# Modulated block: mLSTM and HGRN heads, convolutional feed-forward layer, final normalisation

A Trainium2 kernel in Tile, and a series of changes to it. Each change is traced through the code, then its result is given.

The kernel computes modulation vectors, normalises the context and latent tokens, and runs four mLSTM and four HGRN heads, whose outputs, all but the last HGRN head's, go through `mixd` in DRAM to the output projection. A gated feed-forward layer with a convolution follows, and its 22 gated chunks stay in the `Gt` tiles. The down projection makes two passes, `dh` = 0 and 1, each filling 512 output columns of eight token tiles in `po`. Large matrix products use operands split by `S.copy` or `S.activation` and a subtraction into a rounded part and a remainder, with three matmuls per product. The framework orders readers and writers of each tile by semaphores, and `manual_schedule` keeps the written order on the engines it names.

## The inputs

The reference program's inputs, by name, type and shape:

~~~text
x: float32 [1, 1024, 1024]
c: float32 [1, 1024]
ctx: float32 [1, 256, 1024]
c_ctx: float32 [1024]
w_mod: float32 [1, 1024, 6144]
b_mod: float32 [1, 6144]
norm1_w: float32 [1, 1024]
w_in: float32 [1, 1024, 4624]
mlstm_gate_b: float32 [1, 16]
mlstm_conv_w: float32 [1, 3, 3, 1024]
mlstm_norm_w: float32 [1, 512]
hgrn_lb_logits: float32 [2, 2, 512]
hgrn_norm_w: float32 [1, 512]
w_out: float32 [1, 1024, 1024]
norm2_w: float32 [1, 1024]
w_up: float32 [1, 1024, 5632]
ffn_conv_w: float32 [1, 3, 3, 5632]
w_down: float32 [1, 2816, 1024]
final_norm_w: float32 [1024]
~~~

## The kernel

This version passes the check below. Parts that the changes do not touch are left out, as marked.

~~~python
import itertools
import math
from contextlib import ExitStack
import concourse.bass as bass
import concourse.tile as tile
from concourse import bass_utils, mybir
from concourse._compat import with_exitstack
F32 = mybir.dt.float32
F32R = mybir.dt.float32r
I32 = mybir.dt.int32
AF = mybir.ActivationFunctionType
ALU = mybir.AluOpType
PSUM = bass.MemoryType.PSUM
DRAM = bass.MemoryType.DRAM
P = 128
D = 1024
KD = D // P
T = 1024
TC = 256
TA = T + TC
NCX = TC // P
NLT = T // P
NCH = TA // P
H = 4
GW = 64
GH = T // GW
DFF = 2816
NF = DFF // P
EPS = 1e-6
QS = 128 ** -0.5
BIG = 1e30
NLEV = 7
QF = (0, 1, 2)
MODR = (2, 4, 5, 6, 6, 6, 6, 6, 6)
HPV = 60
EV = ("VAVAV", "VAVAV")
HPM = 60
VPAIR = ((2, 4), (3, 5), (6, 9), (7, 8), (0, 1))
LOADS = "h0c0w0h1c1h2c2w1h3c3h4c4w2h5c5h6c6w3h7c7w0x0w1w2w3w0w1"
NA = 3
KS = 1
HPN = 60
HPS = 60
HPU = 20
HPD = 20
HPP = 20
LE = "VG"
NC0 = 4
VE = ("G", "V")
WARME = 7
CTXH = (4, 7)
RL, R0, R1 = 9 / 27, 16 / 27, 24 / 27
WR = 1.2
FS = (7, 8, 9)
MODS = (3, 3, 3, 2, 2, 1, 0, 0)
MODM = (1, 6, 12)
MODH = (6, 11, 16)
GF = (3, 10, 4, 4, 12, 3)
RT = 23 / 16
RTL = 35 / 16
FLIP = 4
NORMS2 = (0, 0, 0, 0, 2, 2, 2, 2)
PW = (5,)
NORMS = (0, 0, 0, 0, 2, 2, 2, 2)
SLOT = (4, 6, 8)
WARM = 4
NL = 4
NGL = 9
MOVE = ((0, 1, 2, 3), (4, 5, 6, 7))
@with_exitstack
def kernel_body(ctx: ExitStack, tc: tile.TileContext, A: dict, out: bass.AP):
    nc = tc.nc
    ms_cm = tc.manual_schedule(engines={mybir.EngineType.PE})
    ms_cm.__enter__()
    V, S, G, PE, SY = nc.vector, nc.scalar, nc.gpsimd, nc.tensor, nc.sync
    def pool(name, bufs=1, space=None, side=None):
        kw = {}
        if space is not None:
            kw["space"] = space
        if side is not None:
            kw["side"] = side
        return tc.tile_pool(name=name, bufs=bufs, **kw)
    modi = iter(range(MODR[-1], 4 * KD))
    def take(units, n):
        for _ in range(n):
            next(units, None)
    def raw(ap):
        return ap.bitcast(F32)
    cp = ctx.enter_context(pool("const"))
    dp = ctx.enter_context(pool("scratch", space=DRAM))
    wp = ctx.enter_context(pool("weights", bufs=2))
    cst = cp.tile([P, P + 96], F32, name="cst")
    SY.dma_start(out=cst, in_=A["cst"])
    ident = cst[:, 0:P]
    cols = cst[:, P:P + 72]
    cc = cst[:, P + 72:P + 88]
    gbc = cst[0:32, P + 88:P + 89]
    ones = cp.tile([P, P], F32, name="ones")
    V.memset(ones, 1.0)
# ... lines 100 to 103 left out
    hgnw = cols[:, 68:72]
    neghalf = cst[:, P + 89:P + 96]
    mod2 = cp.tile([P, 4 * KD], F32, name="mod2")
    sh2 = mod2[:, KD:2 * KD]
    a2 = mod2[:, 2 * KD:3 * KD]
    mixd = [dp.tile([P, T], F32, name=f"mixd{i}") for i in range(8)]
    gd = dp.tile([P, P], F32, name="gd")
    scd = dp.tile([1, D], F32, name="scd")
    x1d = [dp.tile([P, D], F32, name=f"x1d{i}") for i in range(NLT)]
    def split_weights(src, eng=None, big=None):
        st = wp.tile([P, 8 * P], F32, name="wst", bufs=3)
        SY.dma_start(out=st, in_=src)
        halves = []
        for i in range(2):
            hs_ = slice(i * 512, (i + 1) * 512)
            wh = wp.tile([P, 512], F32R, name="wh", bufs=4) if big is None else big[0][:, hs_]
            S.copy(wh, st[:, hs_])
            wl = wp.tile([P, 512], F32R, name="wl", bufs=4) if big is None else big[1][:, hs_]
            (eng or G).tensor_tensor(wl, st[:, hs_], raw(wh), op=ALU.subtract)
            halves.append((wh, wl))
        return halves
    hp_cm = pool("h", side="left")
    hp = hp_cm.__enter__()
    hh = [hp.tile([P, TA], F32R, name=f"hh{k}") for k in range(KD)]
    hl = [None] * KD
# ... lines 129 to 132 left out
    def pl_tile(name):
        return ps2.tile([P, T], F32, name=name, tag="pl")
    def pc_tile(name):
        return ps1.tile([P, 512], F32, name=name, tag="pc")
    def sc_tile(name):
        return psc.tile([P, 512], F32, name=name, tag="sc")
    vp_cm = pool("vml", side="left")
    vp = vp_cm.__enter__()
    vml = [None] * NCH
    def stage(name, i):
        return vp.tile([P, 2 * H * (P + 1)], F32, name=name, tag=f"vm{i}")[:, 0:T]
    def vml_pair(i):
        t_ = vp.tile([P, 2, H, P + 1], F32, name=f"vml{i}", tag=f"vm{i}")
        G.memset(t_[:, :, :, P:P + 1].rearrange("p a b c -> p (a b) c"), 1.0)
        for j in range(2):
            vml[VPAIR[i][j]] = t_[:, j]
    st_cm = ExitStack()
    act_cm = tc.manual_schedule(engines={mybir.EngineType.Activation, mybir.EngineType.SP, mybir.EngineType.DVE,
                                         mybir.EngineType.Pool})
    act_cm.__enter__()
    sp = st_cm.enter_context(pool("start", side="left"))
    sp2 = st_cm.enter_context(pool("start2", bufs=2, side="left"))
    crow = stage("crow", 2)[0:2, :]
    SY.dma_start(out=crow, in_=A["crow"])
    sel = sp.tile([P, 2], F32, name="sel")
    SY.dma_start(out=sel, in_=A["lmask0"][:, 0:2])
    sccp = sp.tile([P, KD, 32], F32, name="sccp")
    V.memset(sccp, 0.0)
    S.activation(sccp[:, :, 0:2], cc.rearrange("p (j k) -> p k j", k=KD), AF.Silu)
    scb = [vp.tile([P, D], F32, name="scl"), sp.tile([P, D], F32, name="scb")]
    xk = [hp.tile([P, TA], F32, name=f"x{k}", tag=f"hl{k + 1}")[:, TC:TA] for k in range(KD - 1)]
    xk.append(stage("x7", 0))
    hl[0] = hp.tile([P, TA], F32R, name="hl0")
    ssq = [stage(f"ssq{g}", 3 + g)[:, 0:512] for g in range(2)]
    x7g = [slice(g * 512, (g + 1) * 512) for g in range(2)]
    cbs = [pl_tile("cb") for _ in range(2)]
    for j in range(2):
        for g in range(2):
            gs = slice(g * 512, (g + 1) * 512)
            PE.matmul(cbs[j][:, gs], ident[0:2, j:j + 1].to_broadcast([2, P]), crow[:, gs], start=True, stop=True)
    warm = pc_tile("warm")
    for k in range(KD):
        SY.dma_start(out=xk[k], in_=A["xcT"][k * P:(k + 1) * P, TC:TA])
    for k in range(KD):
        for g, gs in enumerate(x7g):
            if k == 0:
                S.activation(ssq[g], xk[k][:, gs], AF.Square)
            elif k == KD - 1 or g == 0:
                w_ = gs if k == KD - 1 else slice(0, T)
                n_ = w_.stop - w_.start
                sq = sp2.tile([P, T], F32, name="sq", tag="ld", bufs=8)
                S.activation(sq[:, 0:n_], xk[k][:, w_], AF.Square)
            if k:
                V.tensor_tensor(ssq[g], ssq[g], sq[:, 0:512] if k == KD - 1 else sq[:, gs], op=ALU.add)
        if WARM <= k < WARME:
            PE.matmul(warm, ones, xk[k][:, 0:512], start=True, stop=True)
        if k in (2, 4):
            S.activation(scb[k // 2 - 1], cbs[k // 2 - 1], AF.Silu)
    b1 = sp.tile([P, KD], F32, name="b1")
    V.tensor_scalar(b1, bmod[:, 8:16], 1.0, None, op0=ALU.add)
    def row_rstd(src, m):
        ss = sc_tile("ss")
        for t in range(m):
            PE.matmul(ss[:, t:t + 1], src[:, t * P:(t + 1) * P], ones[:, 0:1], start=True, stop=True)
        ms = sp2.tile([P, 4], F32, name="ms")
        rr = sp2.tile([P, 4], F32, name="rr")
        V.tensor_scalar(ms[:, 0:m], ss[:, 0:m], 1.0 / D, EPS, op0=ALU.mult, op1=ALU.add)
        G.tensor_tensor(rr[:, 0:m], ms[:, 0:m], neghalf[:, 0:m], op=ALU.pow)
        return rr
    def row_bc(rr, m, dst):
        rb = sc_tile("rb")
        for t in range(m):
            PE.matmul(rb[:, t * P:(t + 1) * P], rr[:, t:t + 1].to_broadcast([P, P]), ident, start=True, stop=True)
        S.copy(dst, rb[:, 0:m * P])
    modw = {}
    sh1 = sp.tile([P, KD, 2], F32, name="sh")
    sc1 = sp.tile([P, KD, 2], F32, name="a1")
    modc = [(sh1[:, k, :], sc1[:, k, :]) for k in range(KD)]
    def sh_load(k):
        modw["h", k] = sp2.tile([P, KD, P], F32, name="wsh", tag="ld", bufs=8)
        SY.dma_start(out=modw["h", k], in_=A["wsh"][k].rearrange("p (a c) -> p a c", a=KD))
    def sc_load(k):
        modw["c", k] = sp2.tile([P, D], F32, name="wsc", bufs=8)
        SY.dma_start(out=modw["c", k], in_=A["wsc"][D + k * P:D + (k + 1) * P, :])
    def mod_mm(k):
        modw["p", k] = md = sc_tile("md")
        for kk in range(KD):
            j = slice(32 * (kk % 4), 32 * (kk % 4) + 32)
            PE.matmul(md[j, 0:P], sccp[:, kk, :], modw["h", k][:, kk, :], start=(kk < 4), stop=(kk >= 4))
    def mod_copy(k):
        modw["s", k] = sp2.tile([P, TC], F32, name="mds", tag="sqc")[:, 0:P]
        S.copy(modw["s", k], modw["p", k][:, 0:P])
    def mod_flip(k):
        PE.matmul(modw["p", k][:, P:P + 2], modw["s", k], sel, start=True, stop=True)
    def mod_out(k):
        V.tensor_scalar(modc[k][0], modw["p", k][:, P:P + 2], bmod[:, k:k + 1], None, op0=ALU.add)
    def mod_scale(k, j):
        aj = modc[k][1][:, j:j + 1]
        w = modw["c", k]
        V.scalar_tensor_tensor(w if j else stage("junk", 2), w, 1.0, scb[j], op0=ALU.mult, op1=ALU.mult, accum_out=aj)
        V.tensor_scalar(aj, aj, b1[:, k:k + 1], n1w[:, k:k + 1], op0=ALU.add, op1=ALU.mult)
    cx = {}
    def h_cols(k, j):
        c0, c1 = (0, TC) if j else (TC, TA)
        return cx["x"][k] if j else xk[k], hh[k][:, c0:c1]
    def h_norm(k, r_, j, eng):
        x_, _ = h_cols(k, j)
        eng.tensor_tensor(x_, x_, r_, op=ALU.mult)
    def h_scale(k, r_, cs):
        V.scalar_tensor_tensor(xk[k][:, cs], xk[k][:, cs], modc[k][1][:, 0:1], r_[:, cs], op0=ALU.mult, op1=ALU.mult)
    def h_hi(k, j):
        x_, hi = h_cols(k, j)
        sh, a1 = modc[k]
        if j == 0:
            S.activation(hi, x_, AF.Identity, bias=sh[:, 0:1])
            return
        S.activation(hi, x_, AF.Identity, bias=sh[:, j:j + 1], scale=a1[:, j:j + 1])
        S.activation(x_, x_, AF.Identity, bias=sh[:, j:j + 1], scale=a1[:, j:j + 1])
    def h_lo(k, j):
        x_, hi = h_cols(k, j)
        if hl[k] is None:
            hl[k] = hp.tile([P, TA], F32R, name=f"hl{k}")
# ... lines 255 to 259 left out
    def ctx_load():
        xc = [stage(f"xc{i}", 4 - i).rearrange("p (k t) -> p k t", k=4) for i in range(2)]
        cx["x"] = [xc[k // 4][:, k % 4, :] for k in range(KD)]
        for i in range(2):
            SY.dma_start(out=xc[i], in_=A["xcT"][4 * i * P:4 * (i + 1) * P, 0:TC].rearrange("(k p) t -> p k t", p=P))
    def ctx_square():
        cx["s"] = sp.tile([P, TC], F32, name="ssqc")
        for k in range(KD):
            x_ = cx["x"][k]
            if k == 0:
                S.activation(cx["s"], x_, AF.Square)
            else:
                sq = sp2.tile([P, TC], F32, name="sqc")
                S.activation(sq, x_, AF.Square)
                V.tensor_tensor(cx["s"], cx["s"], sq, op=ALU.add)
            yield
    def w_load(src, u):
        st = wp.tile([P, 8 * P], F32, name="wst", bufs=3)
        SY.dma_start(out=st, in_=src[u])
        return st
    def w_split(st, eng):
        hs_ = []
        for i in range(2):
            si = st[:, i * 512:(i + 1) * 512]
            wh = wp.tile([P, 512], F32R, name="wh", bufs=4)
            S.copy(wh, si)
            wl = wp.tile([P, 512], F32R, name="wl", bufs=4)
            eng.tensor_tensor(wl, si, raw(wh), op=ALU.subtract)
            hs_.append((wh, wl))
        return hs_
    def v_mm(po, toks, k, wh, wl, mid=(), ks=(0, KD - 1)):
        mid = iter(mid)
        for x, w, first, last in ((hh, wh, True, False), (hh, wl, False, False), (hl, wh, False, True)):
            if not first:
                for f in next(mid, ()):
                    f()
            for t in toks:
                PE.matmul(po[t], x[k][:, t * P:(t + 1) * P], w, start=(k == ks[0] and first), stop=(k == ks[1] and last))
    def v_out(po, t, act):
        (S.copy if act else V.tensor_copy)(vml[t][:, :, 0:P], po[t].rearrange("p (h v) -> p h v", h=H))
    def mod2_tile(i, st=False, sc=None):
        w = sp2.tile([P, D], F32, name="wsc", bufs=8) if st else wp.tile([P, D], F32, name="wst", bufs=3)
        SY.dma_start(out=w, in_=A["wmod2"][i * P:(i + 1) * P, :])
        with tc.high_priority(offset=-HPM):
            V.scalar_tensor_tensor(w, w, 1.0, scb[0] if sc is None else sc, op0=ALU.mult, op1=ALU.mult,
                                     accum_out=mod2[:, i:i + 1])
    LAT0, LAT1, CTX = range(NCX, NCX + 5), range(NCX + 5, NCH), range(NCX)
    wv = A["wvml"]
    wvs, wq = [], []
    lord = [(f, k) for f, k in zip(LOADS[::2], map(int, LOADS[1::2]))]
    def load(*upto):
        while lord:
            f, k = lord.pop(0)
            if f == "w":
                wvs.append(w_load(wv, k))
            else:
                {"h": sh_load, "c": sc_load, "x": lambda k: ctx_load()}[f](k)
            if (f, k) == upto:
                break
    def split(eng):
        wq.extend(w_split(wvs.pop(0), eng))
    rrs = [row_rstd(ssq[g], 4) for g in range(2)]
    load("w", 2)
    wgr = sp.tile([P, KD, 16], F32, name="wgr")
    wgt = sp.tile([P, KD, 32], F32R, name="wgt")
# ... lines 325 to 376 left out
    def h_ctx(ks):
        for k in ks:
            h_norm(k, cx["r"], 1, G)
            h_hi(k, 1)
            h_lo(k, 1)
    for k in range(KD):
# ... lines 383 to 385 left out
        if k == KS + 1:
            cx["r"] = sp.tile([P, TC], F32, name="rc", tag="ssqc")
# ... lines 388 to 400 left out
    gsb = sp2.tile([32, T], F32, name="gsb", tag="wsc", bufs=8)
    gsc = sp2.tile([32, TC], F32, name="gsc", tag="sqc")
    def gate_mm(outs):
        for k in range(KD):
            for x in (hh, hl):
                for o, c0, c1 in outs:
                    PE.matmul(o, wgt[:, k, :], x[k][:, c0:c1], start=(k == 0 and x is hh), stop=(k == KD - 1 and x is hl))
# ... lines 408 to 438 left out
    CMO = {"mq": 0, "mk": 4, "mo": 8, "hq": 12, "zf": 16, "zb": 20, "hg": 24}
    def two(pl):
        return pl[:, 0:512], pl[:, 512:1024]
# ... lines 442 to 453 left out
    TT = list(range(NCX, NCH)) + list(range(NCX))
    def mod2_finish():
        V.tensor_tensor(mod2, mod2, bmod[:, 16:48], op=ALU.add)
        V.scalar_tensor_tensor(a2, a2, 1.0, n2w, op0=ALU.add, op1=ALU.mult)
    def bcast_cols(dst, cols_, tiles):
        for g in range(2):
            p_ = tiles[g]
            for j in range(4):
                k = 4 * g + j
                PE.matmul(p_[:, j * P:(j + 1) * P], cols_[:, k:k + 1].to_broadcast([P, P]), ident, start=True, stop=True)
            S.copy(dst[:, g * 512:(g + 1) * 512], p_)
    def tok_round(src, rnd, eng=None, mods=None, alt=False, nxt=None):
        po = list(two(pl_tile("pv0")))
        if alt:
# ... lines 468 to 494 left out
    def vhg_round(r, nxt=None):
        return tok_round(A["wvhg"], r, eng={"G": G, "V": V}[VE[r]], mods=MODS[4 * r:4 * r + 4], alt=r == 1, nxt=nxt)
    def filler(units, flips, slots):
        acc = [0.0, 0]
        def fill(n):
            acc[0] += n
            acc[1] += 1
            if flips is not None and acc[1] in slots:
                next(flips, None)
            while acc[0] >= 1.0:
                next(units, None)
                acc[0] -= 1.0
# ... lines 507 to 522 left out
    def run(units):
        for _ in units:
            pass
    hv_cm = pool("hv", side="right")
    hv = hv_cm.__enter__()
    vhg = [hv.tile([P, 512], F32, name=f"vhg{t}") for t in range(NCH)]
    def head_norm(hs, g, work, eng):
        s8 = work.tile([P, NLT], F32, name="s8", tag="s8")
        r8 = work.tile([P, NLT], F32, name="r8", tag="r8")
        g4 = slice(4 * g, 4 * g + 4)
        for c in range(4 * g, 4 * g + 4):
            sq = work.tile([P, P], F32, name="junk", tag="junk")
# ... lines 535 to 547 left out
    lbl = cp.tile([P, 2, 2, H], F32, name="lbl")
    lb = cp.tile([P, 2, H], F32, name="lb")
    lbm = cp.tile([P, 2, H], F32, name="lbm")
# ... lines 551 to 559 left out
    with ExitStack() as es:
# ... lines 561 to 563 left out
        mmask = ml.tile([P, 2, P], F32, name="mmask")
        SY.dma_start(out=mmask, in_=A["mmask"].rearrange("p (a b) -> p a b", a=2))
        convw = ml.tile([P, 8, 9], F32, name="convw")
# ... lines 567 to 580 left out
        U = ml.tile([P, 2, 16, H], F32, name="U")
        LF = ml.tile([P, 2, 16, H], F32, name="LF")
        BL = ml.tile([P, 2, 16, H], F32, name="BL")
        M = ml.tile([P, 2, 16, H], F32, name="M")
        MN = ml.tile([P, 2, 16, H], F32, name="MN")
        EM = ml.tile([P, 2, 16, H], F32, name="EM")
        WS = ml.tile([P, 2, 16, H], F32, name="WS")
        DEC = ml.tile([P, 2, 16, H], F32, name="DEC")
        def flat(t):
            return t.rearrange("p a b c -> p (a b c)")
        orders = [list(range(NCH)), [1, 0] + list(range(NCH - 1, 1, -1))]
        def gate_math(units):
            gw = ml4.tile([P, 8, P], F32, name="gw", tag="w4")
            gw2 = ml4.tile([P, 8, P], F32, name="gw2", tag="w4")
# ... lines 595 to 601 left out
            F = gw[:, 0, 0:80].rearrange("p (a b c) -> p a b c", a=2, b=NCH)
# ... lines 603 to 619 left out
            B = gw[:, 2, :]
# ... lines 621 to 629 left out
            def rev(tl):
                return bass.AP(tl.tensor, tl[64:128, P - 1:P].offset, [[tl.ap[0][0], 64], [-1, P]])
# ... lines 632 to 639 left out
            MX = gw[:, 6, :].rearrange("p (a b c) -> p a b c", a=2, b=16)
# ... lines 641 to 671 left out
        gdv = gd.rearrange("(x h) t -> h x t", h=H)
        def conv_img(acc, src, wcol, kset=None):
            a3 = acc.rearrange("p (r c) -> p r c", c=GW)
            s3 = src.rearrange("p (r c) -> p r c", c=GW)
            S.activation(acc, src, AF.Copy, scale=wcol(4))
            yield
            for dy in (0, -1, 1):
                for dx in (-1, 0, 1):
# ... lines 680 to 685 left out
                    V.scalar_tensor_tensor(
                        a3[:, r0:r1, c0:c1], s3[:, r0 + dy:r1 + dy, c0 + dx:c1 + dx],
                        wcol((dy + 1) * 3 + dx + 1), a3[:, r0:r1, c0:c1], op0=ALU.mult, op1=ALU.add)
        def conv_row(acc, src, n, wcol):
            S.activation(acc, src, AF.Copy, scale=wcol(4))
            V.scalar_tensor_tensor(acc[:, 1:n], src[:, 0:n - 1], wcol(3), acc[:, 1:n], op0=ALU.mult, op1=ALU.add)
            V.scalar_tensor_tensor(acc[:, 0:n - 1], src[:, 1:n], wcol(5), acc[:, 0:n - 1], op0=ALU.mult, op1=ALU.add)
# ... lines 693 to 717 left out
        def ml_k(h, pl, pc, st):
            kt = ml.tile([P, TA], F32, name="mkt", bufs=2)
# ... lines 720 to 724 left out
            sk = ml4.tile([P, T], F32, name="msk", tag="w4")
            skc = mlw.tile([P, TC], F32, name="mskc")
# ... lines 727 to 731 left out
        def ml_q(h, pl, pc, st):
            qt = ml.tile([P, T], F32, name="mqt")
# ... lines 734 to 736 left out
            sq = ml4.tile([P, T], F32, name="msq", tag="w4")
# ... lines 738 to 740 left out
        def ml_o(h, pl, pc, st):
            sg = ml.tile([P, T], F32, name="sg") if h % 2 == 0 else vp.tile([P, T], F32, name="sg", tag="scl")
            S.activation(sg, pl, AF.Sigmoid)
            st["o"] = sg
            yield
        def ml_prep(h, qt):
            Wt = []
            Qs = []
            for d in range(2):
                g4 = ml4.tile([P, NLT, P], F32, name="g4", tag="w4")
                SY.dma_start(out=g4, in_=gdv[h, d * 16 + NCX:d * 16 + NCH, :].partition_broadcast(P))
                w4 = ml4.tile([P, NLT, P], F32, name="w4t", tag="w4")
# ... lines 753 to 761 left out
        def ml_scan(h, cur, fill, rate, pre):
            kt, qt = cur["k"], cur["q"]
            ktok = ml.tile([P, NCH, P], F32, name="ktok")
# ... lines 765 to 772 left out
            def update(*a):
                with tc.high_priority(offset=HPU):
                    return update_(*a)
            def update_(d, Cst, c, first, eng=None):
                kw = mlw.tile([P, P], F32, name="kw")
# ... lines 778 to 780 left out
                Cn = mlw.tile([P, P + 1], F32, name="Cst", bufs=3)
# ... lines 782 to 786 left out
            def lead(d):
                Cs = []
                for i in range(NCX + 1):
                    Cs.append(update(d, Cs[-1] if Cs else None, orders[d][i], i == 0, V if LE[d] == "V" else G))
                    fill(rate)
                return Cs
# ... lines 793 to 806 left out
            hs = ml4.tile([P, NLT, P], F32, name="hs", tag="w4")
            for d in range(2):
# ... lines 809 to 812 left out
                for grp in groups:
# ... lines 814 to 827 left out
                    dn = mlw.tile([P, 3, 1], F32, name="dn")
# ... lines 829 to 844 left out
        def ml_flip(h, hs, sg):
            for g in range(2):
                head_flip(hs, g, mlnw[:, h:h + 1], sg, True)
                yield
            SY.dma_start(out=mixd[h], in_=sg)
        units, cur = ml_units(0)
        def busy(units, n):
            for j, _u in enumerate(units):
                if n == 3 and j in MODM:
                    mod2_tile(next(modi))
                work(n)
                yield
# ... lines 857 to 872 left out
            def fill(n):
                base(n)
                work(WR)
# ... lines 876 to 893 left out
    with ExitStack() as es:
        hg = es.enter_context(pool("hg", side="right"))
        hg2 = es.enter_context(pool("hg2", bufs=2, side="right"))
        zf32 = hg.tile([1, P], F32, name="zf32")
        V.memset(zf32, 0.0)
        zr = hg.tile([1, P], F32R, name="zr")
        V.tensor_copy(zr, zf32)
        lmask = hg.tile([P, 5, 32], I32, name="lmask")
        SY.dma_start(out=lmask, in_=A["lmask"].rearrange("p (a b) -> p a b", a=5))
        lmask0 = hg.tile([P, 32], F32, name="lmask0")
        SY.dma_start(out=lmask0, in_=A["lmask0"])
        def q_evac(st, pls):
            QQ = hg2.tile([P, 2, T], F32, name="QQ")
            for g in range(2):
                gs = slice(g * 512, (g + 1) * 512)
                S.activation(QQ[:, 0, gs], pls[g], AF.Sigmoid)
                V.scalar_tensor_tensor(QQ[:, 0, gs], pls[g], QS, QQ[:, 0, gs], op0=ALU.mult, op1=ALU.mult)
            st["q"] = QQ
# ... lines 912 to 926 left out
            def units():
                yield from qu
                zu, zst = zz_units(h, hold[0])
                st.update(zst)
                for _u in zu:
                    st.update(zst)
                    yield
            return units(), st
        def hg_gates(h, st, KK, FF, d):
            for X, sgn in ((FF, 1.0), (KK, -1.0)):
                for (c0, c1, src) in ((0, TC, st[d][0]), (TC, TA, st[d][1])):
                    S.activation(X[:, d, c0:c1], src, AF.Sigmoid, scale=sgn)
                if sgn > 0:
                    G.tensor_scalar(X[:, d, :], X[:, d, :], lbm[:, d, h:h + 1], lb[:, d, h:h + 1], op0=ALU.mult, op1=ALU.add)
                else:
                    V.tensor_scalar(X[:, d, :], X[:, d, :], lbm[:, d, h:h + 1], None, op0=ALU.mult)
        HB = 32
        kgrp = ((0, TC + T // 2), (TC + T // 2, TA))
        def qview(QQ, ci, o, n, Bl):
            return bass.AP(QQ.tensor, QQ.offset + ci * P + o,
                           [list(QQ.ap[0]), [2 * Bl, n // (2 * Bl)], [T + Bl, 2], [1, Bl]])
        lefts = []
        def hg_scan(h, KK, FF, QQ, fill, RT, done):
            Ad = hg.tile([P, NLT, HB], F32, name="Ad")
            Tps = [None, None]
            for l in range(-1, NLEV):
                Bl = 1 << max(l, 0)
                for g in range(2):
# ... lines 955 to 957 left out
                    if l < 5:
                        ks = slice(TC + g * 512, TC + (g + 1) * 512)
                        X = hg2.tile([P, 512], F32, name="X")
# ... lines 961 to 1013 left out
            tot = hg2.tile([P, 2, NCH], F32, name="tot")
            V.tensor_copy(tot, FF.rearrange("p d (c b) -> p d c b", b=P)[:, :, :, 0])
            At = hg.tile([P, NLT, P], F32, name="At")
# ... lines 1017 to 1021 left out
            SS = hg.tile([P, 2, NLT, P], F32, name="SS")
# ... lines 1023 to 1025 left out
            for g in range(3):
# ... lines 1027 to 1029 left out
                for d in range(2):
# ... lines 1031 to 1034 left out
                    KT = hg2.tile([P, 4, P], F32, name="KT")
# ... lines 1036 to 1042 left out
                for d in range(2):
# ... lines 1044 to 1049 left out
                    for jj, i in enumerate(idx):
                        c, nxt = orders[d][i], orders[d][i + 1]
                        dst = SS[:, d, nxt - NCX, :] if nxt >= NCX else hg2.tile([P, P], F32, name="S0")
# ... lines 1053 to 1060 left out
        def hg_out(h, QQ, At, SS, mid=iter(())):
            vs = slice(h * P, (h + 1) * P)
            hs = hg.tile([P, NLT, P], F32, name="hs")
# ... lines 1064 to 1076 left out
        def hg_flip(h, hs):
            mo = hg.tile([P, T], F32, name="mo", tag="At")
            for g in range(2):
                head_flip(hs, g, hgnw[:, h:h + 1], mo, False)
                yield
            SY.dma_start(out=mixd[4 + h], in_=mo)
        def gate_units(h, sg):
            halves = split_weights(A["wcm"][CMO["hg"] + h], V)
            pl = pl_tile(f"pl_hg{h}")
            for k, _u in enumerate(inproj_mm(halves, two(pl), None)):
                if k == KD - 1:
                    S.activation(sg, pl, AF.Sigmoid)
                    V.tensor_tensor(sg, sg, pl, op=ALU.mult)
                yield
        sgs = []
        stt = nx
        sc2 = sgp.tile([P, T], F32, name="sc2", tag="sg")
        SY.dma_start(out=sc2, in_=scd.partition_broadcast(P))
        def with_mods(units, steps):
            for j, _u in enumerate(units):
                if j in steps:
                    for i in itertools.islice(modi, 1):
                        mod2_tile(i, sc=sc2)
                yield
        hs = None
        for h in range(H):
            KK = hg.tile([P, 2, TA], F32, name="KK")
            FF = hg.tile([P, 2, TA], F32, name="FF")
# ... lines 1105 to 1108 left out
            QQ = stt["q"]
# ... lines 1110 to 1112 left out
            else:
# ... lines 1114 to 1116 left out
                for i in range(H):
                    sgs.append(sgp.tile([P, T], F32, name="sg") if i < 3 else hg2.tile([P, T], F32, name="sg3", tag="QQ"))
# ... lines 1119 to 1123 left out
            def done():
                for _ in units:
                    pass
                if h == H - 1:
                    hp_cm.__exit__(None, None, None)
                    opp_cm = pool("op", side="left")
                    lefts.append((opp_cm, opp_cm.__enter__()))
# ... lines 1131 to 1135 left out
        def mix_split(k, src):
            a_ = opp.tile([P, T], F32R, name=f"mh{k}")
            S.copy(a_, src)
            b_ = opp.tile([P, T], F32R, name=f"ml{k}")
            V.tensor_tensor(b_, src, raw(a_), op=ALU.subtract)
            mh[k], mlo[k] = a_, b_
        def mix_load(k):
            st = opp.tile([P, T], F32, name="mst", bufs=2)
            SY.dma_start(out=st, in_=mixd[k])
            if k >= 4:
                G.tensor_tensor(sgs[k - 4], sgs[k - 4], st, op=ALU.mult)
            mix_split(k, sgs[k - 4] if k >= 4 else st)
        def wout_halves(k, wide=False, eng=V):
            big = [opp.tile([P, T], F32R, name="wbig", tag="mst", bufs=2) for _ in range(2)] if wide else None
            return split_weights(A["wout"][k * P:(k + 1) * P, :], eng, big)
        def out_k(accs, k, halves):
            for t, po in accs.items():
                ts_ = slice(t * P, (t + 1) * P)
                for pi, (x, wi) in enumerate(((mh, 0), (mh, 1), (mlo, 0))):
                    for g in range(2):
                        PE.matmul(po[g], x[k][:, ts_], halves[g][wi],
                                  start=(k == 0 and pi == 0), stop=(k == KD - 1 and pi == 2))
        def out_acc(grp):
            accs = {}
            for t in grp[0:2]:
                pl = pl_tile("po")
                accs[t] = [pl[:, 0:512], pl[:, 512:1024], pl]
            for t in grp[2:]:
                accs[t] = [sc_tile("po"), sc_tile("po"), None]
            return accs
        accs = out_acc((0, 1, 2))
        pts = [None, None]
        def out_first():
# ... lines 1169 to 1172 left out
            for k in range(KD):
# ... lines 1174 to 1189 left out
                if k == FLIP + 2:
                    g1bc = opp.tile([P, D], F32, name="g1bc")
# ... lines 1192 to 1206 left out
    h2h = [h2p.tile([P, T], F32R, name=f"h2h{k}") for k in range(KD)]
    h2l = [h2p.tile([P, T], F32R, name=f"h2l{k}") for k in range(KD)]
    with ExitStack() as es:
        o2 = es.enter_context(pool("o2", bufs=2, side="right"))
        def out_x1(accs):
            x1s = {}
            for t, po in accs.items():
                x1 = o2.tile([P, D], F32, name="x1", bufs=3)
# ... lines 1215 to 1222 left out
        def out_norm(x1s, eng):
            prev = None
            for t, x1 in list(x1s.items()) + [(None, None)]:
                if t is not None:
                    xt = o2.tile([P, D], F32, name="xt", bufs=5)
# ... lines 1228 to 1230 left out
                    s1 = o2.tile([P, 2], F32, name="s1", bufs=4)
# ... lines 1232 to 1241 left out
        def norm_t(xn, tps):
# ... lines 1243 to 1246 left out
            for k0 in range(0, KD, per):
# ... lines 1248 to 1252 left out
                for k in range(k0, k0 + per):
                    tv = tb[:, (k - k0) * n:(k - k0 + 1) * n]
                    S.activation(h2h[k][:, ts_], tv, AF.Identity, bias=sh2[:, k:k + 1], scale=a2[:, k:k + 1])
                    tmp = o2.tile([P, 384], F32, name="ntmp")
# ... lines 1257 to 1296 left out
        for ct in (0, NF):
            halves = wq.pop(0)
            pl = pl_tile("pu")
            up_half(pl, halves, 0)
            early.append((pl, halves))
        next(chain)
        for _ in norms:
            pass
        for pl, halves in early:
            up_half(pl, halves, 1)
    opp_cm.__exit__(None, None, None)
    ms_cm.__exit__(None, None, None)
    ps_cm.close()
    psb = ctx.enter_context(pool("psb", bufs=2, space=PSUM))
    def big_tile(i, name):
        return pl_tile(name) if i % 4 < 2 else psb.tile([P, T], F32, name=name, tag="plb")
    lo = ctx.enter_context(pool("lo", side="left"))
    low = [[lo.tile([P, T], F32R, name=f"low{i}", tag=f"L{i}") for i in range(q, 2 * KD, 2)] for q in range(2)]
    Gp = ctx.enter_context(pool("G", side="left"))
    Gt = [Gp.tile([P, T], F32, name=f"G{j}") for j in range(NGL)]
    g2bc = Gp.tile([P, D], F32, name="g2bc")
    with ExitStack() as es:
        fp = es.enter_context(pool("ff", bufs=2, side="left"))
        f1 = es.enter_context(pool("ff1", bufs=1, side="left"))
        bt = big_tile(2, "bt")
        bcast_cols(g2bc, mod2[:, 3 * KD:4 * KD], (bt[:, 0:512], bt[:, 512:1024]))
        fcw = f1.tile([P, 2 * NF, 9], F32, name="fcw")
        SY.dma_start(out=fcw, in_=A["ffcw"].rearrange("p (a b) -> p a b", b=9))
        def up(ct):
# ... lines 1326 to 1332 left out
            return pl
        def conv2(acc, src, wcol):
            a3 = acc.rearrange("p (r c) -> p r c", c=GW)
            s3 = src.rearrange("p (r c) -> p r c", c=GW)
            S.activation(acc, src, AF.Copy, scale=wcol(4))
            for dy in (0, -1, 1):
                for dx in (-1, 0, 1):
                    if dy == 0 and dx == 0:
                        continue
                    r0, r1 = max(0, -dy), GH - max(0, dy)
# ... lines 1343 to 1347 left out
        def g_pool(j):
            return Gp if j < NGL else Gr
        def down_ops(c, dh, kind):
            if c % 2 == 0:
                st = wp.tile([P, 2, 512], F32, name="wst", bufs=3)
                SY.dma_start(out=st, in_=A["wdown"][dh, c // 2].rearrange("p (a b) -> p a b", a=2))
                pst["s"] = st
                if kind == 2:
                    pst["w"] = [g_pool(c - NF + NL + i).tile([P, 2, 512], F32R, name="wd", tag=f"G{c - NF + NL + i}")
                                for i in range(2)]
            src = pst["s"][:, c % 2, :]
            if kind == 2:
                wh, wl = [w[:, c % 2, :] for w in pst["w"]]
                gh, gl = [g_pool(j).tile([P, T], F32R, name="gd", tag=f"G{j}")
                          for j in range(NL + 2 * (c - NF + NL), NL + 2 * (c - NF + NL) + 2)]
            else:
                wh = wp.tile([P, 512], F32R, name="wh", bufs=4)
                wl = wp.tile([P, 512], F32R, name="wl", bufs=4)
                if kind:
                    gh, gl = [lo.tile([P, T], F32R, name="gd", tag=f"L{2 * (c % 2) + i}") for i in range(2)]
                else:
                    gh = Gr.tile([P, T], F32R, name="gh")
                    gl = Gr.tile([P, T], F32R, name="gl")
            S.copy(wh, src)
            G.tensor_tensor(wl, src, raw(wh), op=ALU.subtract)
            S.copy(gh, Gt[c])
            (G if dh == 0 and c < 3 else V).tensor_tensor(gl, Gt[c], raw(gh), op=ALU.subtract)
            return gh, gl, wh, wl
        def up_src(ct, last):
            pl = up(ct)
            if not last:
                return pl
            src = fp.tile([P, T], F32, name="src", tag="cb")
            S.copy(src, pl)
            return src
        for j in range(NF):
# ... lines 1384 to 1387 left out
            if j == len(MOVE) + 1:
                h2h[:], h2l[:] = low
                h2_cm.__exit__(None, None, None)
                Gr = ctx.enter_context(pool("Gr", side="right"))
                Gt.extend(Gr.tile([P, T], F32, name=f"G{i}") for i in range(NGL, NF))
# ... lines 1393 to 1398 left out
            cb = fp.tile([P, T], F32, name="cb", tag="cb")
            conv2(cb, pl, lambda i: fcw[:, NF + j, i:i + 1])
            G.tensor_tensor(Gt[j], Gt[j], cb, op=ALU.mult)
    dn_ = ctx.enter_context(pool("dn", bufs=2, side="right"))
    d1 = ctx.enter_context(pool("d1", bufs=1, side="right"))
    fnw = d1.tile([P, D], F32, name="fnw")
    SY.dma_start(out=fnw, in_=A["fnw"].partition_broadcast(P))
    ms_cm = tc.manual_schedule(engines={mybir.EngineType.PE})
    ms_cm.__enter__()
    ys = [lo.tile([P, D], F32, name=f"y{t}", tag=f"L{4 + t}") for t in range(NLT)]
    s0 = d1.tile([P, NLT, 2], F32, name="s0")
    pre = [pre0]
    for dh in range(2):
        ds_ = slice(dh * 512, (dh + 1) * 512)
        pp = [big_tile(i, "pd") for i in range(NLT // 2)]
        po = [pp[t % 4][:, (t // 4) * 512:(t // 4 + 1) * 512] for t in range(NLT)]
        def part(c, last, dh=dh):
            return down_ops(c, dh, 2 if last else 1)
        def mm(t, c, gh, gl, wh, wl):
            ts_ = slice(t * P, (t + 1) * P)
            for pi, (x, w) in enumerate(((gh, wh), (gh, wl), (gl, wh))):
                PE.matmul(po[t], x[:, ts_], w,
                          start=(c == 0 and pi == 0), stop=(c == NF - 1 and pi == 2))
        n = NF - NL * dh
        for c in range(n):
            if dh == 0 and 6 <= c < 6 + NLT:
                SY.dma_start(out=ys[c - 6], in_=x1d[c - 6])
            ops = pre.pop(0) if pre else part(c, False)
            for t in (0, 4, 1, 5, 2, 6, 3, 7):
                mm(t, c, *ops)
        rest = [part(c, True) for c in range(n, NF)]
        yt = []
        slots = itertools.cycle(range(12, 16))
        def evac(t):
            if not yt:
                pair = lo.tile([P, T], F32, name="ytmp", tag=f"L{next(slots)}")
                yt.extend((pair[:, 0:512], pair[:, 512:1024]))
            tmp = yt.pop(0)
            V.tensor_tensor(tmp, po[t], g2bc[:, ds_], op=ALU.mult)
            return tmp
        def acc(t, tmp):
            y = ys[t][:, ds_]
            V.tensor_tensor(y, y, tmp, op=ALU.add)
            sq = dn_.tile([P, 512], F32, name="fsq")
            S.activation(sq, y, AF.Square, accum_out=s0[:, t, dh:dh + 1])
            return y
        if dh == 0:
            order = (0, 4, 1, 5, 2, 6, 3, 7)
            tmps = [evac(t) for t in order]
            pre = [part(c, False, 1) for c in range(2)]
            for t, tmp in zip(order, tmps):
                y = acc(t, tmp)
                G.tensor_tensor(y, y, fnw[:, ds_], op=ALU.mult)
            continue
        def final(t, y):
            rs = dn_.tile([P, 2], F32, name="rs")
            G.tensor_tensor(rs[:, 0:1], s0[:, t, 0:1], s0[:, t, 1:2], op=ALU.add)
            G.tensor_scalar(rs[:, 0:1], rs[:, 0:1], 1.0 / D, EPS, op0=ALU.mult, op1=ALU.add)
            G.tensor_tensor(rs[:, 1:2], rs[:, 0:1], neghalf[:, 0:1], op=ALU.pow)
            S.activation(ys[t][:, 0:512], ys[t][:, 0:512], AF.Copy, scale=rs[:, 1:2])
            V.scalar_tensor_tensor(y, y, rs[:, 1:2], fnw[:, ds_], op0=ALU.mult, op1=ALU.mult)
            SY.dma_start(out=out[t * P:(t + 1) * P, :], in_=ys[t])
        ms_cm.__exit__(None, None, None)
        ms_cm = tc.manual_schedule(engines={mybir.EngineType.PE, mybir.EngineType.DVE})
        ms_cm.__enter__()
        pend = None
        for t in range(NLT):
            for i, ops in enumerate(rest):
                mm(t, n + i, *ops)
            cur = (t, acc(t, evac(t)))
            if pend is not None:
                final(*pend)
            pend = cur
        final(*pend)
    ms_cm.__exit__(None, None, None)
def host_layout(inp):
    import numpy as np
    f = np.float32
    x = np.asarray(inp["x"])[0]
    ctx = np.asarray(inp["ctx"])[0]
    w_in = np.asarray(inp["w_in"])[0]
    w_mod = np.asarray(inp["w_mod"])[0]
    b_mod = np.asarray(inp["b_mod"])[0]
    hb = 4 * 512 + 16
    colsets = []
    for base in (0, 512, 1536, hb, hb + 512, hb + 1024, hb + 2048):
        for i in range(4):
            colsets.append(w_in[:, base + i * 128: base + (i + 1) * 128])
    pack = lambda w: np.ascontiguousarray(w.reshape(KD, P, P).transpose(1, 0, 2).reshape(P, KD * P))
    tokpack = lambda w: np.ascontiguousarray(w.reshape(4, 2, P, 512).transpose(0, 2, 1, 3).reshape(4, P, 1024))
    col = lambda v: np.ascontiguousarray(v.reshape(-1, P).T)
    w_up = np.asarray(inp["w_up"])[0]
    p = np.arange(P)
    s, t = p[:, None], p[None, :]
    lm = []
    for l in range(5):
        same = (s >> (l + 1)) == (t >> (l + 1))
        opp = ((s >> l) & 1) != ((t >> l) & 1)
        lm.append((same & opp).astype(np.int32).reshape(4, 32, 4, 32)[np.arange(4), :, np.arange(4), :].reshape(P, 32))
    mm = [np.where(s <= t, -BIG, BIG).astype(f), np.where(s >= t, -BIG, BIG).astype(f)]
    tri = [(s <= t).astype(f), (s >= t).astype(f)]
    w1 = w_mod[:, :2048].reshape(KD, P, 2, KD, P)
    cwpack = lambda w, n: np.ascontiguousarray(w.reshape(9, n, P).transpose(2, 1, 0).reshape(P, n * 9))
    lbl = np.asarray(inp["hgrn_lb_logits"]).reshape(2, 2, 4, P).transpose(3, 0, 1, 2).reshape(P, 16)
    cvec = np.stack([np.asarray(inp["c"])[0], np.asarray(inp["c_ctx"])])
    return {
        "x": np.ascontiguousarray(x),
        "xcT": np.ascontiguousarray(np.concatenate([ctx, x], axis=0).T),
        "wsh": np.ascontiguousarray(w1[:, :, 0].transpose(2, 1, 0, 3).reshape(KD, P, KD * P)),
        "wsc": np.ascontiguousarray(w_mod[:, :2048].T),
        "crow": np.ascontiguousarray(cvec),
        "wmod2": np.ascontiguousarray(w_mod[:, 2048:].T),
        "cst": np.ascontiguousarray(np.concatenate([
            np.eye(P, dtype=f), col(b_mod), col(np.asarray(inp["norm1_w"])[0]), col(np.asarray(inp["norm2_w"])[0]),
            col(np.asarray(inp["mlstm_norm_w"])[0]), col(np.asarray(inp["hgrn_norm_w"])[0]),
            cvec.reshape(16, P).T, np.concatenate([np.asarray(inp["mlstm_gate_b"])[0], np.zeros(P - 16, f)])[:, None],
            np.full((P, 7), -0.5, f)],
            axis=1)),
        "wgt": np.ascontiguousarray(w_in[:, 2048:2064].reshape(KD, P, 16).transpose(1, 0, 2).reshape(P, KD * 16)),
        "wcm": np.stack([pack(np.ascontiguousarray(c)) for c in colsets]),
        "wvml": tokpack(np.ascontiguousarray(w_in[:, 1024:1536])),
        "wvhg": tokpack(np.ascontiguousarray(w_in[:, hb + 1536:hb + 2048])),
        "mlcw": cwpack(np.asarray(inp["mlstm_conv_w"])[0], 8),
        "ffcw": cwpack(np.asarray(inp["ffn_conv_w"])[0], 2 * NF),
        "lbl": np.ascontiguousarray(lbl),
        "wout": np.ascontiguousarray(np.asarray(inp["w_out"])[0]),
        "wup": np.stack([pack(np.ascontiguousarray(w_up[:, i * P:(i + 1) * P])) for i in range(2 * NF)]),
        "wdown": np.ascontiguousarray(np.asarray(inp["w_down"])[0].reshape(NF // 2, 2, P, 2, 512).transpose(3, 0, 2, 1, 4)
                                      .reshape(2, NF // 2, P, 1024)),
        "fnw": np.ascontiguousarray(np.asarray(inp["final_norm_w"])[None]),
        "tri": np.ascontiguousarray(np.concatenate(tri, axis=1)),
        "mmask": np.ascontiguousarray(np.concatenate(mm, axis=1)),
        "lmask0": np.ascontiguousarray(np.tile(np.eye(32, dtype=f), (4, 1))),
        "lmask": np.ascontiguousarray(np.concatenate(lm, axis=1)),
    }
def kernel(**inputs):
    import numpy as _np
    import concourse.bacc as _bacc
    import concourse.tile as _tile
    from concourse import mybir as _mybir
    from concourse.bass_utils import run_bass_kernel_spmd as _run
    nc = _bacc.Bacc("TRN2", target_bir_lowering=False, num_devices=1)
    arrays, args = {}, {}
    for name, a in host_layout(inputs).items():
        arrays[f"in_{name}_dram"] = a
        args[name] = nc.dram_tensor(f"in_{name}_dram", a.shape, _mybir.dt.from_np(a.dtype), kind="ExternalInput").ap()
    o = nc.dram_tensor("out_0_dram", (T, D), F32, kind="ExternalOutput").ap()
# ... lines 1546 to 1550 left out
~~~

## The check

Each version is built for the chip and then run in the instruction-level simulator with its race detector on. The run must end, and the outputs must be finite and agree with the reference within bounds. A version can fail by a data race (a PSUM bank conflict among them), a semaphore race, a deadlock, NaN or inf, wrong values, a read of memory that it has not written, or a refusal by the build. The simulator fills memory that was never written with NaN and refuses most reads of bytes that still belong to an earlier tile. Tile gives a tile its slot at its first write; tiles of one tag take their slots in the order in which the code first writes them, while other ready work may be reordered; a deadlock over slots is found when the kernel is built.

## Change 1, to the kernel above

~~~diff
--- before.py
+++ after.py
@@ -1440,7 +1440,7 @@
             y = ys[t][:, ds_]
             V.tensor_tensor(y, y, tmp, op=ALU.add)
             sq = dn_.tile([P, 512], F32, name="fsq")
-            S.activation(sq, y, AF.Square, accum_out=s0[:, t, dh:dh + 1])
+            S.activation(sq, y, AF.Square, scale=D ** -0.5, accum_out=s0[:, t, dh:dh + 1])
             return y
         if dh == 0:
             order = (0, 4, 1, 5, 2, 6, 3, 7)
~~~

The change gives the `Square` activation in `acc` a `scale` of `D ** -0.5`, so that what accumulates into `s0` is scaled, and leaves `final` as printed. Two things are to be checked: whether `sq` has no reader that needs the unscaled squares, and whether the sum taken from `s0` is divided by `D` exactly once before `EPS` is added and the power is taken.

`sq` is an `fsq` tile of `dn_` that only the `Square` activation fills. `acc` returns `y`, and `final` reads `s0`, `ys[t]`, `fnw` and `neghalf`. The scale acts on the activation's input on its way to the function, so `y` in SBUF is unchanged. The first place holds: nothing takes unscaled squares from `sq`.

The Trainium skill, page "ScalarE: Activation LUTs", gives an activation as the function of scale times input plus bias. Each element therefore yields (y · 1024^-0.5)² = y²/1024, and `s0[:, t, dh:dh + 1]` holds half of a row's sum, already divided by `D`. `final` adds the two halves and obtains the mean square m. Its next line, with `1.0 / D, EPS`, divides once more and forms m/1024 + 1e-6.

The power of -0.5 then gives about 32/√m wherever m is well above 1e-3. `S.activation(ys[t][:, 0:512], ...)` and `V.scalar_tensor_tensor(y, y, rs[:, 1:2], ...)` both multiply by it, so both halves of every output row come out about 32 times too large.

Verdict: it gives wrong values.

Result: the version gave wrong values.

~~~text
output 0 (1, 1024, 1024): relative error 3.100e+01 (under 2e-2 is asked for); farthest at (0, 782, 340): 333.77642822265625 for 10.430535316467285
~~~

## Change 2, to the kernel above

~~~diff
--- before.py
+++ after.py
@@ -1406,7 +1406,7 @@
     ms_cm = tc.manual_schedule(engines={mybir.EngineType.PE})
     ms_cm.__enter__()
     ys = [lo.tile([P, D], F32, name=f"y{t}", tag=f"L{4 + t}") for t in range(NLT)]
-    s0 = d1.tile([P, NLT, 2], F32, name="s0")
+    s0 = d1.tile([P, NLT, 4], F32, name="s0")
     pre = [pre0]
     for dh in range(2):
         ds_ = slice(dh * 512, (dh + 1) * 512)
@@ -1414,10 +1414,10 @@
         po = [pp[t % 4][:, (t // 4) * 512:(t // 4 + 1) * 512] for t in range(NLT)]
         def part(c, last, dh=dh):
             return down_ops(c, dh, 2 if last else 1)
-        def mm(t, c, gh, gl, wh, wl):
+        def mm(t, c, gh, gl, wh, wl, cs=slice(0, 512)):
             ts_ = slice(t * P, (t + 1) * P)
             for pi, (x, w) in enumerate(((gh, wh), (gh, wl), (gl, wh))):
-                PE.matmul(po[t], x[:, ts_], w,
+                PE.matmul(po[t][:, cs], x[:, ts_], w[:, cs],
                           start=(c == 0 and pi == 0), stop=(c == NF - 1 and pi == 2))
         n = NF - NL * dh
         for c in range(n):
@@ -1426,6 +1426,11 @@
             ops = pre.pop(0) if pre else part(c, False)
             for t in (0, 4, 1, 5, 2, 6, 3, 7):
                 mm(t, c, *ops)
+            if dh and c + 2 < n:
+                pre.append(part(c + 2, False))
+                take(late[0], 2)
+                if c > 3:
+                    take(late[1], 1)
         rest = [part(c, True) for c in range(n, NF)]
         yt = []
         slots = itertools.cycle(range(12, 16))
@@ -1436,31 +1441,45 @@
             tmp = yt.pop(0)
             V.tensor_tensor(tmp, po[t], g2bc[:, ds_], op=ALU.mult)
             return tmp
-        def acc(t, tmp):
+        def acc(t, tmp, dh=dh, ds_=ds_):
             y = ys[t][:, ds_]
             V.tensor_tensor(y, y, tmp, op=ALU.add)
             sq = dn_.tile([P, 512], F32, name="fsq")
-            S.activation(sq, y, AF.Square, accum_out=s0[:, t, dh:dh + 1])
+            S.activation(sq, y, AF.Square, scale=D ** -0.5, accum_out=s0[:, t, dh:dh + 1])
             return y
         if dh == 0:
             order = (0, 4, 1, 5, 2, 6, 3, 7)
+            ms_cm.__exit__(None, None, None)
+            ms_cm = tc.manual_schedule(engines={mybir.EngineType.PE, mybir.EngineType.DVE, mybir.EngineType.Activation,
+                                                mybir.EngineType.Pool})
+            ms_cm.__enter__()
+            pre = [part(0, False, 1)]
             tmps = [evac(t) for t in order]
-            pre = [part(c, False, 1) for c in range(2)]
-            for t, tmp in zip(order, tmps):
-                y = acc(t, tmp)
-                G.tensor_tensor(y, y, fnw[:, ds_], op=ALU.mult)
+            pre.append(part(1, False, 1))
+            def sums(todo, acc=acc):
+                for t, tmp in todo:
+                    acc(t, tmp)
+                    yield
+            def scaled(fs=fnw[:, ds_]):
+                for t in order:
+                    y = ys[t][:, 0:512]
+                    G.tensor_scalar(s0[:, t, 0:1], s0[:, t, 0:1], 1.0, EPS, op0=ALU.mult, op1=ALU.add)
+                    G.tensor_tensor(y, y, fs, op=ALU.mult)
+                    yield
+            late = (sums(list(zip(order, tmps))), scaled())
             continue
-        def final(t, y):
-            rs = dn_.tile([P, 2], F32, name="rs")
-            G.tensor_tensor(rs[:, 0:1], s0[:, t, 0:1], s0[:, t, 1:2], op=ALU.add)
-            G.tensor_scalar(rs[:, 0:1], rs[:, 0:1], 1.0 / D, EPS, op0=ALU.mult, op1=ALU.add)
-            G.tensor_tensor(rs[:, 1:2], rs[:, 0:1], neghalf[:, 0:1], op=ALU.pow)
-            S.activation(ys[t][:, 0:512], ys[t][:, 0:512], AF.Copy, scale=rs[:, 1:2])
-            V.scalar_tensor_tensor(y, y, rs[:, 1:2], fnw[:, ds_], op0=ALU.mult, op1=ALU.mult)
-            SY.dma_start(out=out[t * P:(t + 1) * P, :], in_=ys[t])
-        ms_cm.__exit__(None, None, None)
-        ms_cm = tc.manual_schedule(engines={mybir.EngineType.PE, mybir.EngineType.DVE})
-        ms_cm.__enter__()
+        def final(t, y, one=True):
+            G.tensor_tensor(s0[:, t, 3:4], s0[:, t, 0:1], s0[:, t, 1:2], op=ALU.add)
+            rs = dn_.tile([P, 1], F32, name="rs")
+            G.tensor_tensor(rs, s0[:, t, 3:4], neghalf[:, 0:1], op=ALU.pow)
+            S.activation(ys[t][:, 0:512], ys[t][:, 0:512], AF.Copy, scale=rs)
+            if not one:
+                S.dma_start(out=out[t * P:(t + 1) * P, 0:512], in_=ys[t][:, 0:512])
+            V.scalar_tensor_tensor(y, y, rs, fnw[:, ds_], op0=ALU.mult, op1=ALU.mult)
+            if one:
+                SY.dma_start(out=out[t * P:(t + 1) * P, :], in_=ys[t])
+            else:
+                SY.dma_start(out=out[t * P:(t + 1) * P, 512:1024], in_=y)
         pend = None
         for t in range(NLT):
             for i, ops in enumerate(rest):
@@ -1469,7 +1488,7 @@
             if pend is not None:
                 final(*pend)
             pend = cur
-        final(*pend)
+        final(*pend, False)
     ms_cm.__exit__(None, None, None)
 def host_layout(inp):
     import numpy as np
~~~

The change defers the first half's sums and `fnw` scaling into generators run during the second pass, orders four engines by hand, and reworks `final`. Two things are to be checked: whether each deferred `acc` and `scaled` step addresses first-half data and precedes that tile's `final`, and whether the written order lets every `gd`, `wh`, `wl` and `ytmp` tile get its slot.

In the second pass `n` is 22 - 4 = 18, so `c + 2 < n` holds for `c` from 0 to 15. `take(late[0], 2)` runs the eight `acc` calls by `c` = 3, and `take(late[1], 1)` runs the eight `scaled` steps at `c` = 4 to 11. The defaults `acc=acc`, `dh=dh`, `ds_=ds_` and `fs=fnw[:, ds_]` are evaluated while `dh` is 0, so these steps address columns 0 to 511 and `s0[:, t, 0:1]`, written before it is read. `final` stands after the loop. It adds two sums already divided by `D`, with `EPS` in one of them. The first place holds.

`part(c + 2, False)` takes the two `gd` tags of chunk `c` and is written after that chunk's `mm` calls, while `mm` of `c + 1` uses the other pair. At most three chunks share the four `wh` and four `wl` slots. The first pass's `ytmp` tiles on `L12` to `L15` are read for the last time by `c` = 3, before the second pass's first `evac`. The `gd` and `wd` tiles of `rest` take the slots of `Gt[0]` to `Gt[11]`, which the `part` calls of those chunks, written earlier, read last. In each case the slot's last reader is written before its next owner, so no circle forms.

Verdict: it passes the check.

Result: the version passed the check.

## Change 3, on top of change 2

~~~diff
--- before.py
+++ after.py
@@ -1414,10 +1414,10 @@
         po = [pp[t % 4][:, (t // 4) * 512:(t // 4 + 1) * 512] for t in range(NLT)]
         def part(c, last, dh=dh):
             return down_ops(c, dh, 2 if last else 1)
-        def mm(t, c, gh, gl, wh, wl, cs=slice(0, 512)):
+        def mm(t, c, gh, gl, wh, wl):
             ts_ = slice(t * P, (t + 1) * P)
             for pi, (x, w) in enumerate(((gh, wh), (gh, wl), (gl, wh))):
-                PE.matmul(po[t][:, cs], x[:, ts_], w[:, cs],
+                PE.matmul(po[t], x[:, ts_], w,
                           start=(c == 0 and pi == 0), stop=(c == NF - 1 and pi == 2))
         n = NF - NL * dh
         for c in range(n):
@@ -1441,7 +1441,7 @@
             tmp = yt.pop(0)
             V.tensor_tensor(tmp, po[t], g2bc[:, ds_], op=ALU.mult)
             return tmp
-        def acc(t, tmp, dh=dh, ds_=ds_):
+        def acc(t, tmp):
             y = ys[t][:, ds_]
             V.tensor_tensor(y, y, tmp, op=ALU.add)
             sq = dn_.tile([P, 512], F32, name="fsq")
~~~

The change drops the `cs` argument from `mm` and the `dh` and `ds_` default arguments from `acc`. Two things are to be checked: whether `mm` still multiplies the same 512 columns of `w` into `po[t]`, and whether each `acc` call, including those made through `sums`, uses the half of `ys` and the column of `s0` that belong to its `tmp`.

`po[t]` is a 512-column view of a `pp` tile, and `down_ops` returns `wh` and `wl` 512 columns wide, as `[P, 512]` tiles or as `w[:, c % 2, :]` of `[P, 2, 512]`. The removed default was `slice(0, 512)`, so `mm` multiplies the same columns.

`sums` is created in the first pass, but its steps run under `if dh and c + 2 < n`, where `dh` is 1 and `ds_` is `slice(512, 1024)`. Its default `acc=acc` keeps the first function, yet that function now looks up `dh` and `ds_` when called. All eight deferred calls, at `c` = 0 to 3, therefore put their sums in `s0[:, t, 1:2]`. They also add first-half `tmp` values to the second half of `ys[t]`, a second fault that raises nothing there.

At `c` = 4 `scaled` takes its first step, with `t` = 0: `G.tensor_scalar(s0[:, t, 0:1], s0[:, t, 0:1], ...)`. Column 0 of `s0` has received no write since the tile got its slot, so these bytes still belong to whatever tile lay there before: `d1` is on the right side, where pools such as `hg` and `o2` have closed. The simulator refuses this read.

Verdict: it reads memory that it has not written, or goes out of bounds.

Result: the version read memory that it had not written, or went out of bounds.

~~~text
RuntimeError: Attempt to read data for sbuf tensor s0_11029 (id: 1329) accessed memory that's potentially conflicting with
  - ntmp_7778 (line 1256, id: 1021)
~~~

## Change 4, on top of change 2

~~~diff
--- before.py
+++ after.py
@@ -1414,10 +1414,10 @@
         po = [pp[t % 4][:, (t // 4) * 512:(t // 4 + 1) * 512] for t in range(NLT)]
         def part(c, last, dh=dh):
             return down_ops(c, dh, 2 if last else 1)
-        def mm(t, c, gh, gl, wh, wl, cs=slice(0, 512)):
+        def mm(t, c, gh, gl, wh, wl):
             ts_ = slice(t * P, (t + 1) * P)
             for pi, (x, w) in enumerate(((gh, wh), (gh, wl), (gl, wh))):
-                PE.matmul(po[t][:, cs], x[:, ts_], w[:, cs],
+                PE.matmul(po[t], x[:, ts_], w,
                           start=(c == 0 and pi == 0), stop=(c == NF - 1 and pi == 2))
         n = NF - NL * dh
         for c in range(n):
@@ -1445,7 +1445,7 @@
             y = ys[t][:, ds_]
             V.tensor_tensor(y, y, tmp, op=ALU.add)
             sq = dn_.tile([P, 512], F32, name="fsq")
-            S.activation(sq, y, AF.Square, scale=D ** -0.5, accum_out=s0[:, t, dh:dh + 1])
+            S.activation(sq, y, AF.Square, accum_out=s0[:, t, dh:dh + 1])
             return y
         if dh == 0:
             order = (0, 4, 1, 5, 2, 6, 3, 7)
~~~

The change drops the `cs` argument from `mm` and the `scale` argument from the `Square` activation in `acc`. Two things are to be checked: whether `s0` holds a mean over `D` when `scaled` adds `EPS` and `final` takes the power, and whether `mm` still covers all 512 columns of `po[t]` and `w`.

In the version it starts from, the 1/`D` of the mean comes only from `scale=D ** -0.5` in `acc`. Now `Square` accumulates plain squares, so `s0[:, t, 0:1]` and `s0[:, t, 1:2]` each hold a sum over 512 columns. `scaled` computes `s0 * 1.0 + EPS`, with 1.0 as its factor, and `final` adds column 1 and stores the total in `s0[:, t, 3:4]`. No division follows before `G.tensor_tensor(rs, s0[:, t, 3:4], neghalf[:, 0:1], op=ALU.pow)`.

With m the mean square of a row, the power acts on 1024·m + 1e-6. `rs` is therefore about 1/(32·√m), a thirty-second of the wanted factor. `final` multiplies the first half through `S.activation(..., scale=rs)` and the second through `V.scalar_tensor_tensor(y, y, rs, ...)`, so every output row is about 32 times too small. The first place breaks.

For `mm`, `po[t]` is a 512-column view and every `w` from `down_ops` has 512 columns, the extent of the removed `slice(0, 512)`. That place holds, and the values stay wrong.

Verdict: it gives wrong values.

Result: the version gave wrong values.

~~~text
output 0 (1, 1024, 1024): relative error 9.687e-01 (under 2e-2 is asked for); farthest at (0, 782, 340): 0.32595449686050415 for 10.430535316467285
~~~

## Change 5, on top of change 2

This one passes the check and is taken as given; a later change starts from it.

~~~diff
--- before.py
+++ after.py
@@ -1414,10 +1414,10 @@
         po = [pp[t % 4][:, (t // 4) * 512:(t // 4 + 1) * 512] for t in range(NLT)]
         def part(c, last, dh=dh):
             return down_ops(c, dh, 2 if last else 1)
-        def mm(t, c, gh, gl, wh, wl, cs=slice(0, 512)):
+        def mm(t, c, gh, gl, wh, wl):
             ts_ = slice(t * P, (t + 1) * P)
             for pi, (x, w) in enumerate(((gh, wh), (gh, wl), (gl, wh))):
-                PE.matmul(po[t][:, cs], x[:, ts_], w[:, cs],
+                PE.matmul(po[t], x[:, ts_], w,
                           start=(c == 0 and pi == 0), stop=(c == NF - 1 and pi == 2))
         n = NF - NL * dh
         for c in range(n):
~~~

## Change 6, to the kernel above

~~~diff
--- before.py
+++ after.py
@@ -36,7 +36,7 @@
 EV = ("VAVAV", "VAVAV")
 HPM = 60
 VPAIR = ((2, 4), (3, 5), (6, 9), (7, 8), (0, 1))
-LOADS = "h0c0w0h1c1h2c2w1h3c3h4c4w2h5c5h6c6w3h7c7w0x0w1w2w3w0w1"
+LOADS = "h0c0h1w0c1h2c2h3w1c3h4c4w2h5c5h6c6w3h7c7w0x0w1w2w3w0w1"
 NA = 3
 KS = 1
 HPN = 60
@@ -66,6 +66,7 @@
 WARM = 4
 NL = 4
 NGL = 9
+RING = ((0, 2, 12, 14), (0, 2))
 MOVE = ((0, 1, 2, 3), (4, 5, 6, 7))
 @with_exitstack
 def kernel_body(ctx: ExitStack, tc: tile.TileContext, A: dict, out: bass.AP):
@@ -90,7 +91,7 @@
     dp = ctx.enter_context(pool("scratch", space=DRAM))
     wp = ctx.enter_context(pool("weights", bufs=2))
     cst = cp.tile([P, P + 96], F32, name="cst")
-    SY.dma_start(out=cst, in_=A["cst"])
+    S.dma_start(out=cst, in_=A["cst"])
     ident = cst[:, 0:P]
     cols = cst[:, P:P + 72]
     cc = cst[:, P + 72:P + 88]
~~~

The change moves `h1` and `h3` ahead of `w0` and `w1` in `LOADS`, adds a constant `RING`, and loads `cst` from the Activation queue. Two things are to be checked: whether the new order of loads lets every `ld`, `wsc` and `wst` tile get its slot and land before its reader, and whether every reader of `cst` waits for the moved load.

`load("w", 2)` takes the list through the first `w2`. Old and new prefixes hold the same thirteen entries, `h0` to `h4`, `c0` to `c4` and `w0` to `w2`, and the rest of the string is equal. Within each letter the order is unchanged, so `ld`, `wsc` and `wst` are filled in the same sequence and only their interleaving on the SP queue differs.

`h1` and `h3` can now hold back `w0` and `w1`, because the `ld` tag's eight slots were filled by the eight `sq` tiles. Those are freed by the `V.tensor_tensor` adds into `ssq`, which need the `xk` loads written earlier on SP and no `w` tile. The queue moves on, and every reader waits for its own tile's load. The first place holds.

`cst` is one tile with one load, a plain fp32 copy. `ident`, `cols`, `cc`, `gbc` and `neghalf` are slices of it, so each reader depends on that load. The Trainium skill, page "DMA: Bandwidth & Descriptors", says the full completion count means that the data has landed, for either issuing queue. `RING` emits no instruction. The second place holds.

Verdict: it passes the check.

Result: the version passed the check.

## Change 7, on top of change 5

~~~diff
--- before.py
+++ after.py
@@ -1434,18 +1434,18 @@
         rest = [part(c, True) for c in range(n, NF)]
         yt = []
         slots = itertools.cycle(range(12, 16))
-        def evac(t):
+        def evac(t, cs=slice(0, 512)):
             if not yt:
                 pair = lo.tile([P, T], F32, name="ytmp", tag=f"L{next(slots)}")
                 yt.extend((pair[:, 0:512], pair[:, 512:1024]))
-            tmp = yt.pop(0)
-            V.tensor_tensor(tmp, po[t], g2bc[:, ds_], op=ALU.mult)
+            tmp = yt.pop(0)[:, cs]
+            V.tensor_tensor(tmp, po[t][:, cs], g2bc[:, ds_][:, cs], op=ALU.mult)
             return tmp
-        def acc(t, tmp, dh=dh, ds_=ds_):
-            y = ys[t][:, ds_]
+        def acc(t, tmp, cs=slice(0, 512), q=dh):
+            y = ys[t][:, ds_][:, cs]
             V.tensor_tensor(y, y, tmp, op=ALU.add)
             sq = dn_.tile([P, 512], F32, name="fsq")
-            S.activation(sq, y, AF.Square, scale=D ** -0.5, accum_out=s0[:, t, dh:dh + 1])
+            S.activation(sq[:, cs], y, AF.Square, scale=D ** -0.5, accum_out=s0[:, t, q:q + 1])
             return y
         if dh == 0:
             order = (0, 4, 1, 5, 2, 6, 3, 7)
~~~

The change gives `evac` and `acc` a column slice `cs`, and replaces the `dh` and `ds_` defaults of `acc` with `q=dh`. Two things are to be checked: whether the `tmp`, `po[t]`, `g2bc` and `sq` slices agree in width and columns, and whether every `acc` call, including those made through `sums`, addresses the half of `ys` that its `tmp` belongs to.

With `cs` at `slice(0, 512)`, `tmp` is the whole 512-column half of a `ytmp` tile, and `po[t][:, cs]`, `g2bc[:, ds_][:, cs]` and `sq[:, cs]` are 512 columns each. First-pass `evac` calls run while `ds_` is `slice(0, 512)`, so they use the right half of `g2bc`. The first place holds.

`acc` binds `q` to 0 when it is defined in the first pass, but `y = ys[t][:, ds_][:, cs]` looks `ds_` up when called. `sums` runs its eight `acc` calls at `c` = 0 to 3 of the second pass, where `ds_` is `slice(512, 1024)`. Each first-half `tmp` is therefore added to columns 512 to 1023 of `ys[t]`. The squares of those columns go to `s0[:, t, 0:1]`, so `scaled` reads a written cell and nothing is refused.

`scaled` then multiplies `ys[t][:, 0:512]` by `fnw` although the feed-forward term was never added there. Later the second pass's `acc` adds its own `tmp` on top of the misplaced one. The first 512 output columns lack their term, the last 512 carry a foreign one, and `rs` comes from the wrong sums.

Verdict: it gives wrong values.

Result: the version gave wrong values.

~~~text
output 0 (1, 1024, 1024): relative error 8.472e-01 (under 2e-2 is asked for); farthest at (0, 782, 340): 0.11150755733251572 for 10.430535316467285
~~~
